# A change to a kernel

A Trainium2 kernel in Tile. Each change is traced through the code before it is run; then its result is given, and at the end why.

## The inputs

From the reference program:

~~~python
D_MODEL = 1024
BATCH = 1
SEQ = 256
DEPTH = 2
CHUNK = 64
N_META = 16
N_A_LAYERS = DEPTH // 2
N_B_LAYERS = DEPTH - N_A_LAYERS
D_RNN = 3 * D_MODEL // 2
N_LRU_BLOCKS = 16
LRU_BLOCK = D_RNN // N_LRU_BLOCKS
LRU_C = 8.0
CONV_A_WIDTH = 4
N_FOX_HEADS = 16
FOX_HEAD_DIM = D_MODEL // N_FOX_HEADS
Q_BLOCK = 128
D_FF = ((8 * D_MODEL // 3 + 255) // 256) * 256
CONV_F_WIDTH = 3
DN_ALPHA = (2 * DEPTH) ** 0.25
DN_BETA = (8 * DEPTH) ** -0.25
LN_EPS = 1e-5
D_FF_2 = 2752
HEAD_DIM = 64
HEAD_SLOTS = 16
NUM_BUCKETS = 32
T5_MAX_EXACT = 16
T5_MAX_DIST = 128
GATHER_Q_BLOCK = 32
RMS_EPS = 1e-6
NEG_INF = -1e30
MLA_HEADS = 8
MLA_NOPE = 64
MLA_ROPE = 32
MLA_V = 64
MLA_Q_LORA = 256
MLA_KV_LORA = 128
ROPE_THETA = 10000.0
NSA_HEADS = 8
NSA_GROUPS = 2
NSA_HPG = NSA_HEADS // NSA_GROUPS
NSA_CMP_LEN = 32
NSA_CMP_STRIDE = 16
NSA_CMP_HID = 256
NSA_SLC_BLOCK = 64
NSA_SLC_TOP = 8
NSA_WINDOW = 512
NSA_FORCED = 1e6
DIL_PAIRS = ((128, 1), (512, 4), (2048, 16))
DIL_HPG = 4
def setup_inputs(seed=0):
    out = dict(first_inputs(seed))
    for name, value in second_inputs(seed + 1).items():
        if name != "x":
            out[name + "_2"] = value
    return out
def setup_inputs(seed=0):
    import zlib
    import numpy as np
    out = dict(_drawn_inputs(seed))
    spreads = {}
    factors = {'a_conv_b': 2.803,
     'a_b_r': 8.0,
     'a_b_i': 8.0,
     'kv_f_b': 3.04,
     'f_conv_b': 6.01,
     'mla_q_norm_g_2': 8.0,
     'mla_kv_norm_g_2': 4.787,
     'mla_qk_g_2': 8.0,
     'nsa_cmp_pe_2': 3.775,
     'nsa_qk_g_2': 8.0,
     'dil_qk_g_2': 8.0,
     'moba_qk_g_2': 8.0}
    for name, (base, spread) in spreads.items():
        noise = np.random.default_rng([zlib.crc32(name.encode()), seed]).standard_normal(out[name].shape)
        drawn = base * np.exp(spread * noise) if base else spread * noise
        out[name] = jnp.asarray(drawn.astype(out[name].dtype))
    for name, factor in factors.items():
        out[name] = (out[name] * factor).astype(out[name].dtype)
    return out
~~~

## The kernel

This version passes the check below. Parts that the changes do not touch are left out, as marked.

~~~python
import math
import concourse.bass as bass
import concourse.tile as tile
from concourse import mybir
F32 = mybir.dt.float32
F32R = mybir.dt.float32r
AF = mybir.ActivationFunctionType
OP = mybir.AluOpType
AX = mybir.AxisListType
PSUM = bass.MemoryType.PSUM
DRAM = bass.MemoryType.DRAM
D = 1024
KC = 8
S = 256
NM = 16
L = S + NM
# ... lines 17 to 21 left out
class Kernel:
    def __init__(self, tc, a, out, dbg=None):
        self.tc, self.nc, self.a, self.out, self.dbg = tc, tc.nc, a, out, dbg
    def tile(self, shape, tag, dt=F32, bufs=None):
        self.n = getattr(self, "n", 0) + 1
        kw = {} if bufs is None else {"bufs": bufs}
        return self.sb.tile(list(shape), dt, tag=tag, name=f"{tag}_{self.n}", **kw)
    def psum(self, tag="s"):
        self.n = getattr(self, "n", 0) + 1
        return self.pp.tile([128, 512], F32, tag=tag, name=f"p{tag}_{self.n}")
    def big(self, i, shape, dt=F32):
        return self.tile(shape, f"B{i}", dt)
    def split(self, hi, lo, src, hi_eng="act", lo_eng="dve"):
        nc = self.nc
        if hi_eng == "act":
            nc.scalar.copy(hi, src)
        else:
            nc.vector.tensor_copy(hi, src)
        (nc.vector if lo_eng == "dve" else nc.gpsimd).tensor_sub(lo, src, hi)
    def mm3(self, ps, wh, wl, xh, xl, start, stop):
        mm = self.nc.tensor.matmul
        mm(ps, wh, xh, start=start, stop=False)
        mm(ps, wh, xl, start=False, stop=False)
        mm(ps, wl, xh, start=False, stop=stop)
    def raw(self, src, k, w):
# ... lines 47 to 50 left out
            t = self.tile([128, kn, w], "raw")
# ... lines 52 to 61 left out
        hi = self.tile([128, k, w], "wh", F32R)
        lo = self.tile([128, k, w], "wl", F32R)
# ... lines 64 to 78 left out
    def gemm_out(self, W, K, xs, epilogue, load=None, mid=None):
        nk = -(-K // 128)
        groups = [(k0, min(2, nk - k0)) for k0 in range(0, nk, 2)]
        for half in range(2):
            pss = [self.psum("g") for _ in range(4)]
            rawt = {}
            for k0, kn in groups:
# ... lines 86 to 88 left out
                    t = self.tile([128, 4, 512], "raw")
# ... lines 90 to 100 left out
                hi = self.tile([128, kn, 512], "wh", F32R)
                lo = self.tile([128, kn, 512], "wl", F32R)
# ... lines 103 to 105 left out
                if rows2 == 128:
                    self.split(hi, lo, rawt[:, q : q + kn, :])
                else:
                    if kn == 2:
                        self.split(hi[:, 0, :], lo[:, 0, :], rawt[:, q, :])
                    self.split(hi[:rows2, kn - 1, :], lo[:rows2, kn - 1, :], rawt[:rows2, q + kn - 1, :])
                last = k0 + kn == nk
                if half == 1 and k0 == 2:
                    if mid:
                        mid()
                    self.ada(self.plan["mid"])
                for m in range(4):
                    for j in range(kn):
                        k = k0 + j
                        rr = min(128, K - k * 128)
                        xh, xl = xs(k)
                        ms = slice(m * 128, m * 128 + 128)
                        self.mm3(
                            pss[m][:, : xh.shape[-1]], hi[:rr, j, ms], lo[:rr, j, ms], xh, xl, k == 0, k == nk - 1
                        )
                    if last:
                        epilogue(half * 4 + m, pss[m][:, : xh.shape[-1]])
# ... lines 128 to 145 stand in the diff
        self.xl = self.tile([128, KC, L], "xl", F32R, bufs=1)
    def out_norm(self, W, K, xs, hp, T, gcol, bcol, x0, last=False):
        nc = self.nc
        x = self.x[:, :, x0 : x0 + T]
        mm = nc.tensor.matmul
        e = lambda: self.tile([128, T], "e")
        st = {}
        def square(m):
            q = e()
            nc.scalar.activation(q, hp[:, m, :], AF.Square)
            return q
        def add(key, v, eng):
            if key in st:
                eng.tensor_add(st[key], st[key], v)
            else:
                st[key] = v
        def epi(m, ps):
            if m < 4:
                nc.vector.scalar_tensor_tensor(hp[:, m, :], x[:, m, :], ALPHA, ps, op0=OP.mult, op1=OP.add)
            else:
                nc.vector.tensor_add(hp[:, m, :], hp[:, m, :], ps)
                q = square(m)
                if m < 7:
                    add("S2", q, nc.gpsimd)
                else:
                    st["q"] = q
        def mid():
# ... lines 173 to 179 left out
            for c in range(4):
                nc.gpsimd.tensor_sub(hp[:, c, :], hp[:, c, :], k)
                add("S2", square(c), nc.gpsimd)
            st["S1"] = e()
            nc.gpsimd.tensor_add(st["S1"], hp[:, 0, :], hp[:, 1, :])
            add("S1", hp[:, 2, :], nc.gpsimd)
            add("S1", hp[:, 3, :], nc.gpsimd)
        self.gemm_out(W, K, xs, epi, mid=mid)
        mean = self.psum("s")[:, :T]
        mm(mean, self.onesD, st["S1"], start=True, stop=False)
        for c in range(4, 8):
            mm(mean, self.onesD, hp[:, c, :], start=False, stop=c == 7)
        ms = self.psum("s")[:, :T]
        mm(ms, self.onesD, st["S2"], start=True, stop=False)
        mm(ms, self.onesD, st["q"], start=False, stop=True)
        mb = e()
        nc.scalar.copy(mb, mean)
# ... lines 197 to 199 left out
        for c in range(KC):
            nc.gpsimd.tensor_sub(hp[:, c, :], hp[:, c, :], mb)
        r = self.rsqrt(v, self.eps_ln, 1e-5, T)
# ... lines 203 to 205 left out
        for c0 in range(0, KC, 2):
            for c in (c0, c0 + 1):
# ... lines 208 to 214 stand in the diff
                nc.vector.tensor_sub(xl[:, c, :], x[:, c, :], xh[:, c, :])
        self.ada(self.plan["ln"])
    def warm(self, src):
        t = self.tile([128, 1], "warm")
        self.nc.scalar.activation(t, src[:, 0:1], AF.Abs_reciprocal_sqrt, bias=self.eps_ln, scale=0.0)
    def rsqrt(self, v, eps_col, eps, T):
# ... lines 221 to 223 left out
        nc.scalar.activation(y, v, AF.Abs_reciprocal_sqrt, bias=eps_col, scale=1.0)
        nc.vector.scalar_tensor_tensor(t, v, eps, y, op0=OP.add, op1=OP.mult)
        nc.vector.scalar_tensor_tensor(t, t, -0.5, y, op0=OP.mult, op1=OP.mult)
        nc.vector.scalar_tensor_tensor(y, t, 1.5, y, op0=OP.add, op1=OP.mult)
        return y
    def load_x(self):
        nc, a = self.nc, self.a
        x0 = self.big(0, [128, D])
        x1 = self.big(1, [128, D])
        x2 = self.big(2, [16, D])
# ... lines 234 to 237 left out
        for c in range(KC):
# ... lines 239 to 242 left out
            self.transpose(ps[:, 256:272], x2[:, cs])
# ... lines 244 to 250 stand in the diff
        cb, br, bi, lam = (mc[:, 48 + 12 * i : 60 + 12 * i] for i in range(4))
        sp2 = self.tile([128, 12], "sp2", bufs=1)
# ... lines 253 to 258 left out
        nc.scalar.activation(e, e, AF.Exp, scale=-1.0)
# ... lines 260 to 264 left out
        p = self.atanh_series(s, [128, 12])
# ... lines 266 to 271 stand in the diff
        rec = [self.big(4, [128, 6, L]), self.big(5, [128, 6, L])]
        asum = self.big(2, [128, 6, L])
        tt = self.big(3, [128, 6, L])
        def rec_epi(i, ps):
            m = i - 12
            y = rec[m // 6][:, m % 6, :]
            nc.scalar.activation(y, ps, AF.Identity, bias=cb[:, m : m + 1], scale=cw(3, m))
            for j in (1, 2, 3):
                nc.vector.scalar_tensor_tensor(
                    y[:, j:], ps[:, : L - j], cw(3 - j, m), y[:, j:], op0=OP.mult, op1=OP.add
# ... lines 282 to 286 left out
        def load_bands(h):
            pieces = [(0, 0, 0, 96, 0), (96, 0, 1, 32, 0), (0, 1, 1, 64, 32), (64, 1, 2, 64, 0), (0, 2, 2, 32, 64), (32, 2, 3, 96, 0)]
            for b, w in zip(bands, (a["a_w_r"], a["a_w_i"])):
                for p0, kc, blk, n, r0 in pieces:
                    dst = b[p0 : p0 + n, :, :].rearrange("p (s k) c -> p s k c", k=3)[:, :, kc, blk * 96 : blk * 96 + 96]
                    src = w[0, h * 8 : h * 8 + 8].rearrange("(s b) r c -> r s b c", b=4)[r0 : r0 + n, :, blk, :]
                    nc.gpsimd.dma_start(dst, src)
        def gates(sb):
            h, s2 = sb // 2, sb % 2
            if s2 == 0:
                load_bands(h)
# ... lines 298 to 304 stand in the diff
                wh = self.tile([128, 2, nk, 128], "wh", F32R)
# ... lines 306 to 312 stand in the diff
                    ps = self.psum("g")[:, :L]
                    for j, k in enumerate(kl):
                        self.mm3(ps, wh[:, g, j, :], wl[:, g, j, :], rh[:, k, :], rl[:, k, :], j == 0, j == nk - 1)
                    o = self.tile([128, L], "e")
                    nc.scalar.activation(o, ps, AF.Tanh, bias=(hbr, hbi)[g][:, m : m + 1], scale=0.5)
                    th.append(o)
# ... lines 319 to 326 stand in the diff
            q = rec[h]
            for mm in range(6):
                A, t = asum[:, mm, :], tt[:, mm, :]
# ... lines 330 to 343 stand in the diff
        self.gemm_in(W, [(DR + c, w) for c, w in blocks], self.xh, self.xl, 0, L, rec_epi)
        g0, g1, g2 = self.big(0, [128, 8, L], F32R), self.big(1, [128, 8, L], F32R), self.big(6, [128, 8, L], F32R)
        def gs(k):
            if k < 8:
                return g0[:, k, :], g1[:, k, :]
# ... lines 349 to 355 stand in the diff
            nc.scalar.activation(y, ps, AF.Gelu_apprx_tanh)
            nc.gpsimd.tensor_mul(y, y, rec[m // 6][:, m % 6, :])
# ... lines 358 to 371 stand in the diff
        s2 = self.tile(shape, "m2", bufs=1)
        p = self.tile(shape, "m3", bufs=1)
        nc.vector.tensor_mul(s2, s, s)
        nc.vector.tensor_scalar_mul(p, s2, 1.0 / 15)
        for d in (13, 11, 9, 7, 5, 3):
            nc.vector.scalar_tensor_tensor(p, p, 1.0 / d, s2, op0=OP.add, op1=OP.mult)
        nc.vector.scalar_tensor_tensor(p, p, 1.0, s, op0=OP.add, op1=OP.mult)
        return p
    def conv_ffn(self, layer):
        nc, a = self.nc, self.a
        cols = self.col_f[layer]
        cw = lambda k, m: cols[k // 2][:, (k % 2) * 44 + m : (k % 2) * 44 + m + 1]
# ... lines 384 to 386 left out
        T = L if full else S
        N = n1 - n0
        gb = [self.big(i, [128, 8, T], F32R) for i in range(6)]
# ... lines 390 to 392 left out
        def conv(m, ps):
            y = self.tile([128, T], "e")
            if full:
                nc.scalar.activation(y, ps, AF.Identity, bias=cb(m), scale=cw(2, m))
                for j in (1, 2):
                    nc.vector.scalar_tensor_tensor(
                        y[:, j:], ps[:, : T - j], cw(2 - j, m), y[:, j:], op0=OP.mult, op1=OP.add
# ... lines 400 to 425 left out
        hp = self.big(6, [128, 8, T])
        ln = self.col_ln[:, 32 + layer * 8 : 56 + layer * 8]
        self.out_norm(a["f_w_out"][layer], DF1, gs, hp, T, ln[:, 0:8], ln[:, 16:24], L - T, not full)
    def fox(self):
# ... lines 430 to 436 left out
        O = self.big(4, [128, 8, 258])
        oh = self.big(5, [128, 8, 258], F32R)
        ol = self.big(6, [128, 8, 258], F32R)
# ... lines 440 to 448 left out
        ps = self.psum("s")
# ... lines 450 to 455 left out
        nc.scalar.activation(t, y, AF.Tanh, scale=0.5)
# ... lines 457 to 492 left out
        def vb(g):
# ... lines 494 to 503 left out
        for g in range(2):
# ... lines 505 to 508 left out
            jobs = []
# ... lines 510 to 522 left out
        hp = self.big(0, [128, 8, 258])
        ln = self.col_ln
# ... lines 525 to 532 left out
        ps = self.psum("s")
# ... lines 534 to 537 left out
        st = self.tile([32, 2], "st")
        self.softmax(pl, ps[:32, :16], maskL, st[:, 0:1], st[:, 1:2])
        nc.vector.tensor_scalar_mul(pl, pl, st[:, 1:2])
        ps = self.psum("s")
# ... lines 542 to 544 left out
        ps = self.psum("s")
# ... lines 546 to 549 left out
    def fox_pair(self, c, qT, kT, V, vbd, cr, eh, cmask, pmT, O):
        nc = self.nc
        ctx = {}
        def S(hh):
# ... lines 554 to 562 left out
            st = self.tile([128, 4], "st")
# ... lines 564 to 568 left out
        def F(hh):
# ... lines 570 to 577 left out
            if hh == 1:
                ps = self.psum("s")
                self.transpose(ps[:64, 0:128], ctx["PM"].rearrange("p a h k -> p (a h k)"))
                for i in range(2):
                    rr = slice(32 * i, 32 * i + 32)
                    nc.vector.tensor_copy(pmT[rr, 128 * i : 128 * i + 128], ps[rr, :128])
        def Vs():
            ps = self.psum("s")
            nc.tensor.matmul(ps[:, 0:256], vbd[:, c * 128 : c * 128 + 128], pmT, start=True, stop=False)
            for j in range(2):
                pt = ctx["pt", j]
                rr = slice(64 * j, 64 * j + 64)
# ... lines 590 to 602 left out
        nc.scalar.activation(P, P, AF.Exp, bias=mx, scale=-1.0, accum_out=rden)
        nc.vector.reciprocal(rden, rden)
    def ada(self, n):
        nc, a = self.nc, self.a
        for _ in range(min(n, 36 - self.ada_i)):
            l, b = divmod(self.ada_i, 18)
            self.ada_i += 1
            ps = self.psum("g")
            for k0 in range(0, KC, 4):
                t = self.tile([128, 4, 512], "raw")
                nc.sync.dma_start(
                    t,
                    a["ada_w_2"][l, k0 * 128 : (k0 + 4) * 128, b * 512 : b * 512 + 512].rearrange("(k p) c -> p k c", p=128),
                )
                for j in range(4):
                    nc.tensor.matmul(
                        ps[32 * j : 32 * j + 32, :],
                        self.cact[:, k0 + j : k0 + j + 1].to_broadcast([128, 32]),
                        t[:, j, :],
                        start=k0 == 0,
                        stop=k0 == 4,
                    )
            e = self.tile([128, 512], "p")
            nc.scalar.copy(e, ps)
            ps = self.psum("s")
            for j in range(4):
                self.transpose(ps[:, j * 128 : j * 128 + 128], e[:, j * 128 : j * 128 + 128])
            m = self.tile([128, 4], "ns")
            nc.vector.tensor_reduce(
                out=m, in_=ps.rearrange("p (j g r) -> p j g r", g=4, r=32)[:, :, :, 0], op=OP.add, axis=AX.X
            )
            nc.vector.tensor_add(self.mod[l][:, 4 * b : 4 * b + 4], m, self.col_ada[l][:, 4 * b : 4 * b + 4])
    def modulate(self, l, n):
# ... lines 636 to 638 left out
        mod = self.mod[l]
# ... lines 640 to 699 left out
                    hi = self.tile([128, KC, 128], "wh", F32R)
                    lo = self.tile([128, KC, 128], "wl", F32R)
# ... lines 702 to 728 left out
        ps = [self.psum("g")[:, :w] for _ in range(2)]
# ... lines 730 to 734 left out
                hi = self.tile([128, jn, w], "wh", F32R)
                lo = self.tile([128, jn, w], "wl", F32R)
# ... lines 737 to 752 left out
        nc.scalar.activation(y, st, AF.Abs_reciprocal_sqrt, bias=self.eps_rms, scale=1.0)
        nc.vector.scalar_tensor_tensor(t, st, 1e-6, y, op0=OP.add, op1=OP.mult)
        nc.vector.scalar_tensor_tensor(t, t, -0.5, y, op0=OP.mult, op1=OP.mult)
        nc.vector.scalar_tensor_tensor(st, t, 1.5, y, op0=OP.add, op1=OP.mult)
# ... lines 757 to 759 left out
        nc.scalar.activation(sq, x, AF.Square, scale=x.shape[2] ** -0.5)
        nc.vector.tensor_reduce(out=st, in_=sq, op=OP.add, axis=AX.X)
    def pipeline(self, jobs, fill=None):
        n = len(jobs)
        for i in range(-2, n + 3):
            for stage, at in ((0, i + 2), (1, i), (2, i - 2), (3, i - 3)):
                if 0 <= at < n and jobs[at][stage]:
                    jobs[at][stage]()
            if fill and 0 <= i < n:
                fill(i)
    def attn_probs(self, ps, b0, b1, gates=None):
        nc = self.nc
        P = self.tile([128, 384], "p")
        st = self.tile([128, 4], "st")
# ... lines 774 to 784 left out
        ps = self.psum("s")
# ... lines 786 to 790 left out
    def pv(self, ps, V0, V1, pt):
        mm = self.nc.tensor.matmul
        mm(ps[:, 0:128], V0, pt[:, 0:128], start=True, stop=True)
        mm(ps[:, 128:256], V0, pt[:, 128:256], start=True, stop=False)
        mm(ps[:, 128:256], V1, pt[:, 256:384], start=False, stop=True)
    def scores(self, qT, kT):
        ps = self.psum("s")
        mm = self.nc.tensor.matmul
        mm(ps[:, 0:128], qT[:, 0:128], kT[:, 0:128], start=True, stop=True)
        mm(ps[:, 128:384], qT[:, 128:256], kT, start=True, stop=True)
        return ps
    def even_mixer(self, l):
# ... lines 803 to 806 left out
        z = [self.big(0, [128, 1720]), self.big(1, [128, 1720])]
        xh, xl = self.xh, self.xl
        def block(c0, w):
            def epi(t, ps):
                nc.scalar.copy(z[t][:, c0 : c0 + w], ps)
            self.gemm_tm(W, KC, xh, xl, c0, w, epi)
        block(0, 416)
        st = []
        for t in range(2):
            s = self.tile([128, 3], "st0")
            junk = self.tile([128, 256], "e")
            nc.scalar.activation(junk, z[t][:, 0:256], AF.Square, scale=1.0 / 16, accum_out=s[:, 0:1])
            nc.scalar.activation(junk[:, :128], z[t][:, 256:384], AF.Square, scale=128**-0.5, accum_out=s[:, 1:2])
# ... lines 820 to 836 stand in the diff
            self.head_ms(s[:, 0:8], z[t][:, 416:928].rearrange("p (h d) -> p h d", d=64))
            self.head_ms(s[:, 8:10], z[t][:, 1184:1312].rearrange("p (h d) -> p h d", d=64))
# ... lines 839 to 845 stand in the diff
                nc.sync.dma_start(t, Wo[0:512, cs].rearrange("(k p) c -> p k c", p=128))
# ... lines 847 to 849 left out
        self.gemm_out(Wo, D, lambda k: (oh[:, k, :], ol[:, k, :]), self.residual(self.mod[l][:, 40:48]), rawload)
    def put_o(self, oh, ol, ps):
# ... lines 852 to 858 stand in the diff
        nc.gpsimd.dma_start(rope, a["const_rope"].rearrange("(t p) c -> p t c", p=128))
        gr = self.tile([128, 2, 32], "gr", bufs=1)
        g = a["mla_qk_g_2"][j]
        nc.gpsimd.dma_start(gr, bass.AP(tensor=g.tensor, offset=g.offset + 64, ap=[[0, 128], [96, 2], [1, 32]]))
        tab = self.tile([128, 2, 2, 2, 32], "m5", bufs=1)
        for t in range(2):
            for i in range(2):
                c, s = rope[:, t, 0:16], rope[:, t, 16:32]
                T = tab[:, t, i]
# ... lines 868 to 872 left out
        ps = [self.psum("s"), self.psum("s")]
# ... lines 874 to 880 left out
        ch = self.big(2, [128, 6, 256], F32R)
        for i in range(3):
            src = ps[i // 2][:, (i % 2) * 256 : (i % 2) * 256 + 256]
            f = self.tile([128, 256], "e")
# ... lines 885 to 893 stand in the diff
            return lambda t, ps: nc.scalar.copy(kv[:, t, c0 : c0 + w], ps)
        for c0, w in ((0, 512), (512, 256)):
# ... lines 896 to 901 stand in the diff
            k3 = kf[:, t, :].rearrange("p (h d) -> p h d", d=96)
# ... lines 903 to 911 left out
            self.rope(q3[:, :, 64:96], q3[:, :, 64:96], tab[:, t, 0], 8)
            kr = self.tile([128, 1, 32], "e")
# ... lines 914 to 921 stand in the diff
        nc.gpsimd.dma_start(cm, a["const_causal"])
        jobs = []
        for c in range(4):
            ctx = {}
            def Ts(c=c, ctx=ctx):
                for n, src, perm, gain in (("q", q, self.J, mc[0:96, 9:10]), ("k", kf, self.ident, None)):
                    ps = self.psum("s")
                    for i in range(2):
                        for t in range(2):
                            o = i * 256 + t * 128
                            nc.tensor.transpose(
                                ps[:96, o : o + 128], src[:, t, (2 * c + i) * 96 : (2 * c + i) * 96 + 96], perm
                            )
                    x = self.tile([96, 2, 256], "p")
                    xf = x.rearrange("p i n -> p (i n)")
                    if gain is not None:
                        nc.scalar.activation(xf, ps[:96, :], AF.Copy, scale=gain)
                    else:
                        nc.vector.tensor_copy(xf, ps[:96, :])
                    ctx[n] = x
            def Ss(i, c=c, ctx=ctx):
                ps = self.scores(ctx["q"][:, i, :], ctx["k"][:, i, :])
                ctx[i] = self.attn_probs(ps, cm[:, 128:256], cm)
            def Fs(i, c=c, ctx=ctx):
                ctx["pt", i] = self.flip_probs(ctx[i])
            def Vs(c=c, ctx=ctx):
                po = self.psum("s")
# ... lines 949 to 958 stand in the diff
        t2 = self.tile([128, h, 32], "e")
        b = lambda i, sl: tab[:, i, sl].unsqueeze(1).to_broadcast([128, h, sl.stop - sl.start])
# ... lines 961 to 965 left out
    def nsa_compress(self, j, z):
        nc, a = self.nc, self.a
        mc = self.col_misc
        con = self.tile([128, 264], "m2", bufs=1)
        nc.gpsimd.dma_start(con, a["const_nsa"])
        bd, sum2, valid = con[:32, 0:128], con[:, 128:192], con[:, 192:193]
        hid = self.psum("g")
        for i, zc in enumerate((928, 1056)):
# ... lines 974 to 989 left out
                t = self.tile([128, 8, 256], "raw")
# ... lines 991 to 1002 left out
        ps = self.psum("g")
# ... lines 1004 to 1006 left out
        nc.scalar.activation(hs.rearrange("p h n -> p (h n)"), ps[:, 0:128], AF.Silu)
        w2 = self.tile([128, 2, 2, 64], "m3", bufs=1)
        nc.gpsimd.dma_start(w2, a["nsa_cmp_w2_2"][j].rearrange("i (h p) d -> p i h d", p=128))
        ps = self.psum("g")
# ... lines 1011 to 1015 left out
        kv = self.tile([32, 2, 64], "e")
        nc.vector.tensor_copy(kv.rearrange("p i d -> p (i d)"), ps[:32, 0:128])
# ... lines 1018 to 1020 left out
        nc.scalar.activation(junk, kv[:, 0, :], AF.Square, scale=0.125, accum_out=s[:32])
        self.rsqrt_narrow(s)
        nc.vector.tensor_scalar_mul(kv[:, 0, :], kv[:, 0, :], s[:32])
        bd3 = bd.rearrange("p (g d) -> p g d", g=2)
        kb = self.tile([32, 2, 64], "e")
        nc.vector.tensor_mul(kb, bd3, kv[:, 0:1, :].to_broadcast([32, 2, 64]))
        vb = self.tile([32, 2, 64], "m4", bufs=1)
        nc.vector.tensor_mul(vb, bd3, kv[:, 1:2, :].to_broadcast([32, 2, 64]))
        ps = self.psum("g")
        self.transpose(ps[:, :32], kb.rearrange("p g d -> p (g d)"))
# ... lines 1031 to 1042 stand in the diff
            nc.vector.tensor_mul(
# ... lines 1044 to 1050 left out
            nc.scalar.activation(
                F[:, 0:4, t * 128 : t * 128 + 128], ps.rearrange("p (c n) -> p c n", c=4), AF.Copy, scale=mc[:, 3:4]
            )
            for i, (zc, sc) in enumerate(((1184, 8), (1440, 10))):
# ... lines 1055 to 1057 left out
        nc.vector.tensor_copy(F[:, 4:6, :], pk.rearrange("p (i n) -> p i n", i=2))
        gt = []
        for t in range(2):
            g = self.tile([128, 24], "gt0")
            nc.scalar.activation(g, z[t][:, 1696:1720], AF.Tanh, scale=0.5)
            nc.vector.tensor_scalar(g, g, 0.5, 0.5, op0=OP.mult, op1=OP.add)
            ps = self.psum("s")
            nc.tensor.matmul(ps[:, :24], self.J, g, start=True, stop=True)
# ... lines 1066 to 1072 stand in the diff
                nc.tensor.matmul(ps[:, o : o + 32], F[:, c, t * 128 : t * 128 + 128], kcb, start=True, stop=True)
# ... lines 1074 to 1084 left out
        nc.vector.tensor_reduce(out=s[:, 0, :], in_=lf, op=OP.min, axis=AX.X)
        nc.vector.tensor_sub(lf, lf, s[:, 0, :].unsqueeze(2).to_broadcast([128, 16, 16]))
        nc.scalar.activation(lf, lf, AF.Exp, scale=-1.0)
        nc.vector.tensor_reduce(out=s[:, 1, :], in_=lf, op=OP.add, axis=AX.X)
# ... lines 1089 to 1095 left out
        nc.vector.tensor_scalar_mul(s[:, 2, 0:8], s[:, 2, 0:8], valid)
# ... lines 1097 to 1109 stand in the diff
        mm = nc.tensor.matmul
        for c in range(4):
            ctx = {}
            for g in range(2):
                for b in range(2):
                    def Ss(c=c, g=g, b=b, ctx=ctx):
                        h = g * 4 + c
                        r = slice(64 * g, 64 * g + 64)
                        ps = self.scores(F[r, c, :], F[r, 4 + b, :])
# ... lines 1119 to 1122 left out
                    def Vs(c=c, g=g, b=b, ctx=ctx):
                        if g == 0 and b == 0:
                            ctx["po"] = self.psum("g")
                        po = ctx["po"]
                        o = po[64 * g : 64 * g + 64, 0:256]
                        pt = ctx["pt", g, b]
                        vs = slice((1312, 1568)[b] + 64 * g, (1312, 1568)[b] + 64 * g + 64)
                        mm(o, z[0][:, vs], pt[:, 0:256], start=b == 0, stop=False)
                        mm(o[:, 128:256], z[1][:, vs], pt[:, 256:384], start=False, stop=False)
                        if g == 1 and b == 1:
# ... lines 1133 to 1139 stand in the diff
        j = l // 2
        mc = self.col_misc
        v = self.big(0, [128, 2, 1024])
        qT = self.big(3, [128, 8, 256])
        kT = self.big(4, [128, 8, 256])
        T1 = self.big(5, [128, 8, 256])
        T2 = self.big(6, [128, 8, 256])
        O = self.big(1, [128, 4, S])
# ... lines 1148 to 1158 left out
        def flips(dst, cs, z, z0, perm, gain):
            for i, c in enumerate(cs):
# ... lines 1161 to 1165 left out
                if gain is not None:
                    nc.scalar.activation(dst[:, c, :], ps[:, 0:256], AF.Copy, scale=gain)
                else:
                    nc.vector.tensor_copy(dst[:, c, :], ps[:, 0:256])
        def block(src, done):
            z = [None, None]
            def epi(t, ps):
                z[t] = done(t, ps)
            self.gemm_tm(src, KC, xh, xl, 0, 384, epi)
            return z
        def qk(n):
# ... lines 1177 to 1210 left out
        jobs = []
        for pp in range(2):
# ... lines 1213 to 1220 left out
            def Vs(pp=pp, ctx=ctx):
                po = self.psum("s")
# ... lines 1223 to 1232 left out
    def dilated(self, pp, qT, kT, v, T1, T2, O):
# ... lines 1234 to 1240 left out
            P1 = self.tile([128, 3, 256], "wh")
# ... lines 1242 to 1264 left out
        po = self.psum("s")
        mm = nc.tensor.matmul
        for i in range(2):
            o = po[64 * i : 64 * i + 64, 0:256]
            for g in range(3):
                vs = slice(384 * pp + g * 128 + i * 64, 384 * pp + g * 128 + i * 64 + 64)
                pt = pts[i][g]
                if g == 0:
                    mm(o, v[:, 0, vs], pt[:, 0:256], start=True, stop=False)
                mm(o[:, 128:256], v[:, 1, vs], pt[:, 256:384], start=False, stop=False)
                if g > 0:
                    mm(o, v[:, 0, vs], pt[:, 0:256], start=False, stop=g == 2)
        nc.scalar.copy(O[:, pp, :], po[:, 0:256])
    def t5(self):
        nc, a = self.nc, self.a
        tab = self.tile([33, 16], "t5t", bufs=1)
        nc.gpsimd.memset(tab, 1.0)
        nc.gpsimd.dma_start(tab[0:32, :], a["t5_bias_2"])
        self.scr = self.dp.tile([20, 384], F32, name="t5scr")
        rows = [(8, 16, 0), (0, 4, 8), (4, 8, 12), (8, 12, 16)]
        for i, (h0, h1, s0) in enumerate(rows):
            oh = self.tile([33, 384], "p")
            nc.gpsimd.dma_start(oh, a["const_t5"][:, i * 384 : i * 384 + 384])
            ps = self.psum("s")
            nc.tensor.matmul(ps[:16, :384], tab, oh, start=True, stop=True)
            e = self.tile([16, 384], "p")
            nc.vector.tensor_copy(e, ps[:16, :384])
            nc.gpsimd.dma_start(self.scr[s0 : s0 + h1 - h0, :], e[h0:h1, :])
# ... lines 1293 to 1327 stand in the diff
            for h in range(2):
# ... lines 1329 to 1332 left out
                (nc.scalar.copy if h else nc.vector.tensor_copy)(o, ps)
                nc.sync.dma_start(self.out[0, t * 128 : t * 128 + 128, h * 512 : h * 512 + 512], o)
# ... lines 1335 to 1347 stand in the diff
        self.new_x()
# ... lines 1349 to 1374 stand in the diff
    def run(self, upto=99):
        tc, a = self.tc, self.a
        with (
            tc.tile_pool(name="sb", bufs=1) as self.sb,
            tc.tile_pool(name="ps", bufs=1, space=PSUM) as self.pp,
            tc.tile_pool(name="dram", bufs=1, space=DRAM) as self.dp,
        ):
            orig = self.tile
            bufs = {"raw": 5, "wh": 5, "wl": 5, "e": 9, "p": 5, "pt": 3, "st": 8, "G": 4, "ns": 8, "st0": 2, "st1": 4, "st4": 3, "st5": 3}
            pb = {"g": 4, "s": 4}
            def tile_(shape, tag, dt=F32, bufs_=None, **kw):
# ... lines 1386 to 1388 left out
                return orig(shape, tag, dt, b)
            self.tile = tile_
            self.n = 0
            self.plan = {
# ... lines 1393 to 1400 stand in the diff
                self.n += 1
                return self.pp.tile([128, 512], F32, tag="p" + tag, name=f"p{tag}_{self.n}", bufs=pb[tag])
            self.psum = psum
# ... lines 1404 to 1410 stand in the diff
            self.conv_ffn(0)
# ... lines 1412 to 1414 left out
            self.fox()
# ... lines 1416 to 1512 left out
~~~

## The check

Each version is built for the chip and then run in the instruction-level simulator with its race detector on. The run must end, and the outputs must be finite and agree with the reference within bounds. A version can fail by a data race, a semaphore race, a deadlock, NaN or inf, wrong values, a read of memory that it has not written, or a refusal by the build. The simulator fills memory that was never written with NaN and refuses most reads of bytes that still belong to an earlier tile. Tile gives a tile its slot at its first write; tiles of one tag take their slots in the order in which the code first writes them, while other ready work may be reordered; a deadlock over slots is found when the kernel is built.

## Change 1, to the kernel above

~~~diff
--- before.py
+++ after.py
@@ -128,18 +128,17 @@
     def transpose(self, dst, src):
         p = src.shape[0]
         self.nc.tensor.transpose(dst, src, self.ident[:p, :p])
-    def columns(self, name, pieces, eng=None):
-        nc = self.nc
-        n = sum(p.shape[0] for p in pieces)
-        st = self.tile([128, 128], "e")
+    def stage(self, st, pieces, eng=None):
         r = 0
         for p in pieces:
-            (eng or nc.scalar).dma_start(st[r : r + p.shape[0], :], p)
+            (eng or self.nc.gpsimd).dma_start(st[r : r + p.shape[0], :], p)
             r += p.shape[0]
+        return r
+    def columns(self, name, st, n):
         ps = self.psum("s")
         self.transpose(ps[:, :n], st[:n, :])
         t = self.tile([128, n], "col_" + name, bufs=1)
-        nc.vector.tensor_copy(t, ps[:, :n])
+        self.nc.vector.tensor_copy(t, ps[:, :n])
         return t
     def new_x(self):
         self.xh = self.tile([128, KC, L], "xh", F32R, bufs=1)
@@ -208,7 +207,7 @@
                 nc.vector.tensor_mul(hp[:, c, :], hp[:, c, :], r)
                 g, b = gcol[:, c : c + 1], bcol[:, c : c + 1]
                 if last:
-                    nc.scalar.activation(x[:, c, :], hp[:, c, :], AF.Identity, bias=b, scale=g)
+                    nc.vector.tensor_scalar(x[:, c, :], hp[:, c, :], g, b, op0=OP.mult, op1=OP.add)
                     continue
                 nc.scalar.activation(xh[:, c, :], hp[:, c, :], AF.Identity, bias=b, scale=g)
                 nc.vector.tensor_scalar(x[:, c, :], hp[:, c, :], g, b, op0=OP.mult, op1=OP.add)
@@ -244,7 +243,7 @@
             nc.scalar.copy(self.xh[:, c, :], ps[:, :L])
             nc.vector.tensor_copy(self.x[:, c, :], ps[:, :L])
             nc.vector.tensor_sub(self.xl[:, c, :], self.x[:, c, :], self.xh[:, c, :])
-    def recurrent(self, hook):
+    def recurrent(self):
         nc, a = self.nc, self.a
         mc = self.col_mix
         cw = lambda k, m: mc[:, k * 12 + m : k * 12 + m + 1]
@@ -266,6 +265,8 @@
         nc.vector.tensor_scalar(den, lam, -1.0, 0.0, op0=OP.mult, op1=OP.max)
         nc.vector.scalar_tensor_tensor(p, p, 2.0, den, op0=OP.mult, op1=OP.add)
         nc.vector.tensor_scalar_mul(sp2, p, 2.0)
+        msp2 = self.tile([128, 12], "msp2", bufs=1)
+        nc.vector.tensor_scalar_mul(msp2, p, -4.0)
         bands = [self.big(0, [128, 6, 384]), self.big(1, [128, 6, 384])]
         for b in bands:
             nc.gpsimd.memset(b, 0.0)
@@ -298,7 +299,7 @@
             src = rec[h][:, s2 * 3 : s2 * 3 + 3, :]
             rhl = self.big(6, [128, 2, 3, L], F32R)
             rh, rl = rhl[:, 0], rhl[:, 1]
-            self.split(rh, rl, src)
+            self.split(rh, rl, src, lo_eng="pool")
             for mc_ in range(3):
                 kl = [(0, 1), (0, 1, 2), (1, 2)][mc_]
                 nk = len(kl)
@@ -306,7 +307,7 @@
                 wl = self.tile([128, 2, nk, 128], "wl", F32R)
                 for g in range(2):
                     raw = bands[g][:, s2 * 3 + kl[0] : s2 * 3 + kl[0] + nk, mc_ * 128 : mc_ * 128 + 128]
-                    self.split(wh[:, g], wl[:, g], raw)
+                    self.split(wh[:, g], wl[:, g], raw, lo_eng="pool")
                 m = sb * 3 + mc_
                 th = []
                 for g in range(2):
@@ -319,8 +320,8 @@
                 mm = m % 6
                 sp = sp2[:, m : m + 1]
                 nc.scalar.activation(tt[:, mm, :], th[0], AF.Tanh, bias=sp, scale=sp)
-                nc.vector.tensor_scalar_add(th[0], th[0], 1.0)
-                nc.scalar.activation(asum[:, mm, :], th[0], AF.Exp, scale=self.msp4(sp2)[:, m : m + 1])
+                msp = msp2[:, m : m + 1]
+                nc.scalar.activation(asum[:, mm, :], th[0], AF.Exp, bias=msp, scale=msp)
                 rc = rec[h][:, mm, :]
                 nc.vector.scalar_tensor_tensor(rc, th[1], 1.0, rc, op0=OP.add, op1=OP.mult)
         def lru(h):
@@ -330,14 +331,14 @@
                 w = self.tile([128, L], "e")
                 nc.vector.tensor_scalar_add(A, A, 1.0)
                 nc.vector.scalar_tensor_tensor(w, t, 1.0, A, op0=OP.add, op1=OP.mult)
-                nc.vector.tensor_scalar(w, w, -0.5, 2.0, op0=OP.mult, op1=OP.add)
+                nc.gpsimd.tensor_scalar(w, w, -0.5, 2.0, op0=OP.mult, op1=OP.add)
                 nc.gpsimd.tensor_mul(A, A, w)
             nc.scalar.activation(tt, tt, AF.Sqrt)
             for mm in range(6):
                 A, t = asum[:, mm, :], tt[:, mm, :]
                 nc.gpsimd.tensor_mul(t, t, A)
                 nc.vector.scalar_tensor_tensor(t, t, 0.5, q[:, mm, :], op0=OP.mult, op1=OP.mult)
-                nc.vector.tensor_scalar_add(A, A, -1.0)
+                nc.gpsimd.tensor_scalar_add(A, A, -1.0)
                 nc.vector.tensor_tensor_scan(q[:, mm, :], A, t, 0.0, OP.mult, OP.add)
         W = a["a_w_in"][0]
         blocks = [(0, 128), (128, 128), (256, 256), (512, 512), (1024, 512)]
@@ -349,7 +350,6 @@
             return g2[:, k - 8, :], g2[:, k - 4, :]
         def gate_epi(m, ps):
             if m == 1:
-                hook()
                 gates(3)
                 lru(1)
             y = self.tile([128, L], "e")
@@ -358,14 +358,10 @@
             hi, lo = gs(m)
             self.split(hi, lo, y)
         self.gemm_in(W, [(i * 512, 512) for i in range(3)], self.xh, self.xl, 0, L, gate_epi)
+        self.finish_columns()
         ln = self.col_ln
         hp = self.big(2, [128, 8, L])
         self.out_norm(a["a_w_out"][0], DR, gs, hp, L, ln[:, 0:8], ln[:, 16:24], 0)
-    def msp4(self, sp2):
-        if not hasattr(self, "_msp"):
-            self._msp = self.tile([128, 12], "msp", bufs=1)
-            self.nc.vector.tensor_scalar_mul(self._msp, sp2, -2.0)
-        return self._msp
     def atanh_series(self, s, shape):
         nc = self.nc
         n = [0]
@@ -820,17 +816,15 @@
             nc.scalar.activation(junk[:, :32], z[t][:, 384:416], AF.Square, scale=32**-0.5, accum_out=s[:, 2:3])
             self.rsqrt_narrow(s)
             st.append(s)
-        q, kf, kv = self.mla_prep(j, z, st)
-        O = self.big(6, [128, 4, S])
-        self.mla_attn(q, kf, kv, O)
+        ch, tab = self.mla_low(j, z, st)
         block(928, 512)
+        q, kv = self.mla_up(j, ch)
+        block(416, 512)
+        kf, spare = self.mla_norm(z, st, q, kv, tab)
         cmp = self.nsa_compress(j, z)
-        block(416, 512)
         block(1440, 280)
         oh = self.tile([128, KC, S], "xh", F32R)
         ol = self.tile([128, KC, S], "xl", F32R)
-        for c in range(4):
-            self.split(oh[:, c, :], ol[:, c, :], O[:, c, :], lo_eng="pool")
         st = []
         for t in range(2):
             s = self.tile([128, 12], "st1")
@@ -839,7 +833,9 @@
             self.head_ms(s[:, 10:12], z[t][:, 1440:1568].rearrange("p (h d) -> p h d", d=64))
             self.rsqrt_narrow(s)
             st.append(s)
-        self.nsa(z, st, oh, ol, *cmp)
+        self.pipeline(
+            self.mla_jobs(q, kf, kv, oh, ol) + self.nsa_jobs(z, st, oh, ol, *cmp, spare), lambda i: self.ada(self.plan["even"][i])
+        )
         Wo = a["ev_w_out_2"][j]
         def rawload(t, k0, nfull, cs):
             if k0 < 4:
@@ -852,7 +848,7 @@
         o = self.tile([128, S], "e")
         self.nc.vector.tensor_copy(o, ps)
         self.split(oh, ol, o, lo_eng="pool")
-    def mla_prep(self, j, z, st):
+    def mla_low(self, j, z, st):
         nc, a = self.nc, self.a
         mc = self.col_misc
         rope = self.tile([128, 2, 32], "rope", bufs=1)
@@ -885,9 +881,11 @@
             nc.scalar.activation(ch[:, i, :], src, AF.Copy, scale=mc[:, i : i + 1])
             nc.vector.tensor_scalar_mul(f, src, mc[:, i : i + 1])
             nc.vector.tensor_sub(ch[:, 3 + i, :], f, ch[:, i, :])
+        return ch, tab
+    def mla_up(self, j, ch):
+        nc, a = self.nc, self.a
         q = self.big(3, [128, 2, 768])
         kv = self.big(4, [128, 2, 1024])
-        kf = self.big(5, [128, 2, 768])
         def q_epi(c0, w):
             return lambda t, ps: nc.scalar.copy(q[:, t, c0 : c0 + w], ps)
         def kv_epi(c0, w):
@@ -896,6 +894,11 @@
             self.gemm_tm(a["mla_w_uq_2"][j], 2, ch[:, 0:2], ch[:, 3:5], c0, w, q_epi(c0, w))
         for c0, w in ((0, 512), (512, 512)):
             self.gemm_tm(a["mla_w_ukv_2"][j], 1, ch[:, 2:3], ch[:, 5:6], c0, w, kv_epi(c0, w))
+        return q, kv
+    def mla_norm(self, z, st, q, kv, tab):
+        nc = self.nc
+        B5 = self.big(5, [128, 2048])
+        kf = B5[:, :1536].rearrange("p (t c) -> p t c", t=2)
         for t in range(2):
             q3 = q[:, t, :].rearrange("p (h d) -> p h d", d=96)
             kv3 = kv[:, t, :].rearrange("p (h d) -> p h d", d=128)
@@ -914,8 +917,8 @@
             nc.vector.tensor_scalar_mul(kr[:, 0, :], z[t][:, 384:416], st[t][:, 2:3])
             self.rope(kr, kr, tab[:, t, 1], 1)
             nc.gpsimd.tensor_copy(k3[:, :, 64:96], kr.to_broadcast([128, 8, 32]))
-        return q, kf, kv
-    def mla_attn(self, q, kf, kv, O):
+        return kf, B5[:, 1536:]
+    def mla_jobs(self, q, kf, kv, oh, ol):
         nc, a = self.nc, self.a
         mc = self.col_misc
         cm = self.tile([128, 256], "m1", bufs=1)
@@ -949,10 +952,10 @@
                 for i in range(2):
                     v = slice((2 * c + i) * 128 + 64, (2 * c + i) * 128 + 128)
                     self.pv(po[64 * i : 64 * i + 64, 0:256], kv[:, 0, v], kv[:, 1, v], ctx["pt", i])
-                nc.scalar.copy(O[:, c, :], po[:, 0:256])
+                self.put_o(oh[:, c, :], ol[:, c, :], po[:, 0:256])
             for i in range(2):
                 jobs.append((None if i else Ts, lambda i=i, f=Ss: f(i), lambda i=i, f=Fs: f(i), Vs if i else None))
-        self.pipeline(jobs)
+        return jobs
     def rope(self, out, x, tab, h):
         nc = self.nc
         t1 = self.tile([128, h, 32], "e")
@@ -1031,12 +1034,13 @@
         kcb = self.tile([128, 32], "kcb")
         nc.vector.tensor_copy(kcb, ps[:, :32])
         return kcb, vb, valid
-    def nsa(self, z, st, oh, ol, kcb, vb, valid):
+    def nsa_jobs(self, z, st, oh, ol, kcb, vb, valid, spare):
         nc, a = self.nc, self.a
         mc = self.col_misc
         T = self.big(2, [128, 8, 256])
         nc.sync.dma_start(T, self.toeplitz(0, 8))
-        F = self.big(6, [128, 6, 256])
+        B6 = self.big(6, [128, 2048])
+        F = B6[:, :1536].rearrange("p (i n) -> p i n", i=6)
         pk = self.psum("s")
         for t in range(2):
             y = self.tile([128, 512], "p")
@@ -1066,7 +1070,7 @@
             g = self.tile([128, 24], f"gt{t}1")
             nc.vector.tensor_copy(g, ps[:, :24])
             gt.append(g)
-        ps = self.psum("s")
+        ps = self.psum("g")
         for t in range(2):
             for c in range(4):
                 o = (t * 4 + c) * 32
@@ -1097,13 +1101,13 @@
         nc.vector.tensor_mul(lf, lf, s[:, 2, :].unsqueeze(2).to_broadcast([128, 16, 16]))
         pct = []
         for c2 in range(2):
-            ps = self.psum("s")
+            ps = self.psum("g")
             for cc in range(2):
                 for t in range(2):
                     src = lc[:, t, 2 * c2 + cc].rearrange("p g n -> p (g n)")
                     o = cc * 256 + t * 128
                     nc.tensor.transpose(ps[:32, o : o + 128], src, self.J)
-            pc = self.tile([32, 512], "p")
+            pc = (spare, B6[:, 1536:])[c2][:32]
             nc.vector.tensor_copy(pc, ps[:32, :])
             pct += [pc[:, 0:256], pc[:, 256:512]]
         jobs = []
@@ -1133,7 +1137,7 @@
                             mm(po[:, 0:256], vb.rearrange("p g d -> p (g d)"), pct[c], start=False, stop=True)
                             self.put_o(oh[:, 4 + c, :], ol[:, 4 + c, :], po[:, 0:256])
                     jobs.append((None, Ss, Fs, Vs))
-        self.pipeline(jobs, lambda i: self.ada(self.plan["nsa"][i]))
+        return jobs
     def odd_mixer(self, l):
         nc, a = self.nc, self.a
         self.modulate(l, 1)
@@ -1293,35 +1297,6 @@
     def toeplitz(self, h0, n):
         s = self.scr
         return bass.AP(tensor=s.tensor, offset=s.offset + h0 * 384, ap=[[1, 128], [384, n], [1, 256]])
-    def columns2(self):
-        nc, a = self.nc, self.a
-        st = self.tile([128, 128], "e")
-        nc.gpsimd.memset(st, 1.0)
-        r = lambda ap: ap.rearrange("(c p) -> c p", p=128)
-        d = nc.scalar.dma_start
-        d(st[0:2, :], r(a["mla_q_norm_g_2"][0]))
-        d(st[2:3, :], a["mla_kv_norm_g_2"])
-        for i, n in enumerate(("nsa_qk_g_2", "dil_qk_g_2", "moba_qk_g_2")):
-            for h in range(2):
-                d(st[3 + 2 * i : 5 + 2 * i, 64 * h : 64 * h + 64], a[n][0])
-        d(st[9:11, 0:64], a["mla_qk_g_2"][0, :, 0:64])
-        d(st[11:43, :], a["nsa_cmp_pe_2"][0].rearrange("i (k l) d -> (i k) (l d)", l=2))
-        d(st[43:51, :], a["c_2"].rearrange("o (c p) -> (o c) p", p=128))
-        ps = self.psum("s")
-        self.transpose(ps[:, :51], st[:51, :])
-        t = self.tile([128, 51], "col_misc", bufs=1)
-        nc.vector.tensor_copy(t, ps[:, :51])
-        for i in (3, 5, 7):
-            nc.vector.scalar_tensor_tensor(t[:, i : i + 1], t[:, i : i + 1], -0.125, t[:, i + 1 : i + 2], op0=OP.mult, op1=OP.mult)
-        nc.vector.scalar_tensor_tensor(t[:, 9:10], t[:, 9:10], -(96**-0.5), t[:, 10:11], op0=OP.mult, op1=OP.mult)
-        self.col_misc = t
-        self.cact = self.tile([128, 8], "cact", bufs=1)
-        nc.scalar.activation(self.cact, t[:, 43:51], AF.Silu)
-        self.col_ada = [
-            self.columns(f"ada{l}", [a["ada_b_2"][l].rearrange("(c p) -> c p", p=128)]) for l in range(2)
-        ]
-        self.mod = [self.tile([128, 72], f"mod{l}", bufs=1) for l in range(2)]
-        self.ada_i = 0
     def store(self):
         nc = self.nc
         for t in range(2):
@@ -1335,13 +1310,15 @@
     def setup(self):
         nc, a = self.nc, self.a
         con = self.tile([128, 256], "con", bufs=1)
-        nc.sync.dma_start(con, a["const_ident"])
+        nc.scalar.dma_start(con, a["const_ident"])
         self.ident, self.J = con[:, 0:128], con[:, 128:256]
         self.onesD = self.tile([128, 128], "onesD", bufs=1)
         nc.vector.memset(self.onesD, 1.0 / D)
         self.eps_ln = self.tile([128, 2], "eps", bufs=1)
         nc.vector.memset(self.eps_ln[:, 0:1], 1e-5)
         nc.vector.memset(self.eps_ln[:, 1:2], 1e-6)
+        t = self.tile([128, 1], "warm")
+        nc.scalar.activation(t, self.eps_ln[:, 0:1], AF.Tanh)
         self.eps_rms = self.eps_ln[:, 1:2]
         self.eps_ln = self.eps_ln[:, 0:1]
         self.x = self.tile([128, KC, L], "x", bufs=1)
@@ -1349,26 +1326,51 @@
     def load_columns(self):
         a = self.a
         r = lambda ap: ap.rearrange("(c p) -> c p", p=128)
-        self.col_mix = self.columns(
-            "mix",
+        rr = lambda n: a[n].rearrange("l (c p) -> (l c) p", p=128)
+        st = self.tile([128, 128], "e")
+        n = self.stage(
+            st,
             [a["a_conv_w"][0].rearrange("k (c p) -> (k c) p", p=128)]
             + [r(a[n][0]) for n in ("a_conv_b", "a_b_r", "a_b_i", "a_lambda")],
         )
-        rr = lambda n: a[n].rearrange("l (c p) -> (l c) p", p=128)
-        self.col_ln = self.columns(
-            "ln",
-            [rr("ln1_g"), rr("ln1_b"), rr("ln2_g"), rr("ln2_b")]
-            + [a["norm_g_2"].rearrange("l n (c p) -> (l n c) p", p=128)],
-        )
-        self.col_f = []
+        self.col_mix = self.columns("mix", st, n)
+        sa, sb = (self.tile([128, 4, 128], "p") for _ in range(2))
+        self.staged = []
+        def put(dst, name, pieces):
+            self.staged.append((name, dst, self.stage(dst, pieces)))
+        put(sa[:, 0], "ln", [rr(n) for n in ("ln1_g", "ln1_b", "ln2_g", "ln2_b")] + [a["norm_g_2"].rearrange("l n (c p) -> (l n c) p", p=128)])
         for l in range(2):
             cw = a["f_conv_w"][l].rearrange("k (c p) -> (k c) p", p=128)
-            self.col_f.append(
-                [
-                    self.columns(f"f{l}a", [cw[0:88]]),
-                    self.columns(f"f{l}b", [cw[88:132], r(a["f_conv_b"][l])]),
-                ]
-            )
+            put((sa, sb)[l][:, 1], f"f{l}a", [cw[0:88]])
+            put((sa, sb)[l][:, 2], f"f{l}b", [cw[88:132], r(a["f_conv_b"][l])])
+        for l in range(2):
+            put((sa, sb)[l][:, 3], f"ada{l}", [r(a["ada_b_2"][l])])
+        misc = sb[:, 0]
+        self.nc.gpsimd.memset(misc, 1.0)
+        d = self.nc.gpsimd.dma_start
+        d(misc[0:2, :], r(a["mla_q_norm_g_2"][0]))
+        d(misc[2:3, :], a["mla_kv_norm_g_2"])
+        for i, n in enumerate(("nsa_qk_g_2", "dil_qk_g_2", "moba_qk_g_2")):
+            for h in range(2):
+                d(misc[3 + 2 * i : 5 + 2 * i, 64 * h : 64 * h + 64], a[n][0])
+        d(misc[9:11, 0:64], a["mla_qk_g_2"][0, :, 0:64])
+        d(misc[11:43, :], a["nsa_cmp_pe_2"][0].rearrange("i (k l) d -> (i k) (l d)", l=2))
+        d(misc[43:51, :], a["c_2"].rearrange("o (c p) -> (o c) p", p=128))
+        self.staged.append(("misc", misc, 51))
+    def finish_columns(self):
+        nc = self.nc
+        col = {name: self.columns(name, st, n) for name, st, n in self.staged}
+        self.col_ln = col["ln"]
+        self.col_f = [[col[f"f{l}a"], col[f"f{l}b"]] for l in range(2)]
+        self.col_ada = [col[f"ada{l}"] for l in range(2)]
+        t = self.col_misc = col["misc"]
+        for i in (3, 5, 7):
+            nc.vector.scalar_tensor_tensor(t[:, i : i + 1], t[:, i : i + 1], -0.125, t[:, i + 1 : i + 2], op0=OP.mult, op1=OP.mult)
+        nc.vector.scalar_tensor_tensor(t[:, 9:10], t[:, 9:10], -(96**-0.5), t[:, 10:11], op0=OP.mult, op1=OP.mult)
+        self.cact = self.tile([128, 8], "cact", bufs=1)
+        nc.scalar.activation(self.cact, t[:, 43:51], AF.Silu)
+        self.mod = [self.tile([128, 72], f"mod{l}", bufs=1) for l in range(2)]
+        self.ada_i = 0
     def dump(self, name, x, sl=slice(None)):
         if self.dbg and name in self.dbg and name != "out":
             self.nc.sync.dma_start(self.dbg[name].rearrange("(c p) t -> p c t", p=128), x)
@@ -1393,8 +1395,8 @@
                 "ln": 1,
                 "rms": 1,
                 "mid": 1,
-                "fox": [1] * 8,
-                "nsa": [0, 1] * 8,
+                "fox": [0, 1] * 4,
+                "even": [0, 0, 1] * 8,
                 "moba": [0, 1, 0, 1],
             }
             def psum(tag="s"):
@@ -1404,7 +1406,7 @@
             self.setup()
             self.load_x()
             self.load_columns()
-            self.recurrent(self.columns2)
+            self.recurrent()
             self.dump("h1", self.x)
             if upto <= 1:
                 return
~~~

### Trace

1. Hunks in order.
- `columns` splits into `stage` (DMAs into a given tile, GpSimd queue by default) and `columns` (one "s" bank, transpose, copy).
- `out_norm`, last case: ScalarE Identity becomes a VectorE `tensor_scalar`.
- `recurrent` loses its hook and gains the `msp2` tile. Three elementwise groups move to GpSimd. `finish_columns` runs after the gate GEMM.
- `even_mixer` is reordered: `mla_low`, block 928, `mla_up`, block 416, `mla_norm`, compress, block 1440. The MLA output buffer in B6 goes, and MLA results pass through `put_o` into `oh`, `ol`.
- MLA jobs and NSA jobs share one `pipeline`, with the fill `self.ada(self.plan["even"][i])`.
- `nsa_jobs`: three PSUM tiles move from "s" to "g". The two `pc` tiles move from "p" to the tails of B5 and B6.
- `columns2` is removed. `load_columns` stages into two "p" tiles. `setup` gains a warm tile and moves the constant DMA to ScalarE.
- The plan: "fox" becomes `[0, 1] * 4`, and "nsa" becomes "even" `[0, 0, 1] * 8`.

2. Does the new Exp compute the same value? Before: `sp2 = 2p`, `_msp = -2*sp2 = -4p`, applied to `th+1`. Now `msp2 = -4p` is both scale and bias: `-4p*th - 4p`. These are equal. `p` is complete before `msp2` reads it, and `th[0]` has no later reader that needs the added 1.

3. Are the GpSimd operands legal? `rl`, `wl`, `w` and `A` are SBUF tiles, and the split sources `rec` and `bands` are SBUF. The Trainium skill's PSUM page bars GpSimd from PSUM. In `put_o` the PSUM source is first copied by `tensor_copy(o, ps)`, so the pool subtraction sees only SBUF. Legal.

4. Is every staged row written? `stage` fills rows 0 to n-1, and `columns` transposes `st[:n, :]`. The misc block is memset to 1.0 and then filled to row 51. Regions: `sa[:,0]` ln; `[:,1]`, `[:,2]` f0a, f0b; `[:,3]` ada0; `sb[:,0]` misc; `sb[:,1..3]` f1a, f1b, ada1. None overlap. `col_ln` is first used after `finish_columns`. The two "p" slots are held until then, leaving three.

5. Shapes in the shared tails: `B5[:, :1536]` is kf, 2 x 768. `B5[:, 1536:]` is 512 wide, and `[:32]` gives the former [32, 512] `pc`. B6 likewise holds F, 6 x 256, plus 512. Each `pc` is written by `tensor_copy` before `pct` is read. The job count is 4*2 + 4*2*2 = 24, and the plan has 24 entries.

6. Does `ada` still produce enough columns? The fox pipeline now gives 4 blocks instead of 8. The calls around "rms" and in `modulate` are left out, so this stays undecided and carries no weight.

7. The merged pipeline now runs `ada` between MLA jobs, where the old call was `self.pipeline(jobs)` without a fill. `ada` takes `e = self.tile([128, 512], "p")`, then `ps = self.psum("s")`, which its transposes of `e` first write. MLA also takes "p" for `x` (q and k, two per c) and for `P` in `attn_probs`. Can five "p" slots, a to e, and four "s" banks hold that in code order?

8. Run by hand. Job 2c holds `Ts`; jobs 2c and 2c+1 hold `Ss`. At step i, stage 0 serves job i+2, stage 1 job i, stage 2 job i-2, stage 3 job i-3.
- i = -2: Ts of c=0: xq0 in a, xk0 in b.
- i = 0: Ts of c=1: xq1 in c, xk1 in d. Ss of job 0: P0 in e. All five are taken. `plan["even"][0]` is 0.
- i = 1: Ss of job 1: its score matmuls are the last readers of xq0 and xk0, so a and b come free. P1 in a. Plan entry 0.
- i = 2: Ts of c=2: xq2 in b. xk2 waits; F of job 0 flips P0 and frees e, so xk2 takes e. The "s" order so far is q bank, k bank, score bank 2, flip bank 0; four banks suffice for that.
- Still i = 2: Ss of job 2 wants P2. Holders: a=P1, b=xq2, c=xq1, d=xk1, e=xk2. P2 must wait.
- End of i = 2: plan entry 2 is 1, so `ada(1)` emits its "p" tile `e` and then its "s" bank.

9. Who can free a slot for P2?
- P1 is freed by F of job 1, at i = 3, whose flip first needs an "s" bank.
- xq1 and xk1 are freed by the scores of job 3, at i = 3, which need an "s" bank.
- xq2 and xk2 are freed by the scores of job 5, later still.

Each of these banks comes after `ada`'s transpose bank in "s" order. Tiles of one tag are first written in code order, so none may be written before `ada`'s transposes. Those transposes read `e`, which needs a "p" slot and comes after P2 in "p" order. The cycle: P2 needs a slot from job 3's scores or job 1's flip; these need `ada`'s "s" bank first; it needs `e`; `e` needs P2 first.

10. Could reordering of ready work break it? The scores of job 3 are otherwise ready, since xq1 and xk1 are written, but their bank is behind `ada`'s in the tag order. A free bank does not help, because the order and not the count blocks it. Is `ada` really active there? It stops only at 36 blocks. The printed calls before this point are `out_norm`'s mid and ln three or four times, four in fox and a few for the second model, about 15, so it emits a block.

11. Did the earlier arrangement avoid this? Without the fill, job 3's scores take the next "s" bank at once, free c and d, and P2 proceeds. The old NSA fill ran beside jobs with no `x` tiles, so "p" held at most three P tiles, two `pc` tiles and `ada`'s `e`; the oldest P could be flipped ahead of that fill. The `pc` move relieves NSA but is not enough for steps 0 to 7 of MLA.

12. Remaining: "pt" at the MLA to NSA boundary. At step 10 pt6, pt7 and pt8 are live, three of three, and Vs of job 7 frees two. That closes. T in B2 follows the last reads of `ch` in `mla_up`.

13. Weighing: arithmetic, staging and operands hold. The slot cycle at i = 2 follows from counts alone and from printed lines, on every schedule that keeps the tag order, and it would be met while the kernel is built. An `ada` shortage, if there is one, would come later. The forecast is a deadlock over the "p" and "s" slots.

Verdict before the run: it deadlocks (chance of passing: 6 in 100).

### Result

The version deadlocked.

~~~text
DeadlockException: Deadlock detected!
Tile B6_2589_17631 (needed by I-17634, InstDMACopy from kernel.py::1153) is waiting for a slot of tag 'B6' of pool 'sb' (bufs=1); all of that tag's slots are held by B6_1746_11962.
Tile p_1782_12111 (needed by I-12113, InstCustomDveAnt from kernel.py::596) is waiting for a slot of tag 'p' of pool 'sb' (bufs=5); all of that tag's slots are held by p_1768_12059, p_1770_12066, p_1775_12084, p_1778_12099, p_1780_12106.
Tile raw_1908_12613 (needed by I-12614, InstDMACopy from kernel.py::609) is waiting for a slot of tag 'raw' of pool 'sb' (bufs=5); all of that tag's slots are held by raw_1863_12429, raw_1864_12435, raw_1885_12520, raw_1886_12526, raw_1907_12607.
If the tiles on a line above must be live at the same time, raise bufs= for their tag or give some of them another tag.
  line 1511, in kernel: with tile.TileContext(nc) as tc:
~~~

## Trying a fix

Steps 8 and 9 found this. The message's p_1782 is P2. Its holders p_1768 and p_1770 are xq1 and xk1, p_1775 is P1, p_1778 and p_1780 are xq2 and xk2. The waits for raw_1908 and B6_2589 follow from it. A repair must keep `ada` out of steps where a P tile waits on later scores.

~~~diff
--- before.py
+++ after.py
@@ -1397,5 +1397,5 @@
                 "mid": 1,
                 "fox": [0, 1] * 4,
-                "even": [0, 0, 1] * 8,
+                "even": [0, 0, 0, 1, 0, 1] * 4,
                 "moba": [0, 1, 0, 1],
             }
~~~

The fill now runs at steps 3, 5, 9, 11, 15, 17, 21 and 23. At 3 and 5 the job's scores have freed the older pair of `x` tiles and its flip one P. Two x tiles, two P tiles and `e` then make exactly five. NSA steps hold no `x`. Eight blocks, 24 entries and the space total are unchanged. The risk is a hidden fault: a shortage of `ada` blocks after the shorter fox plan, or a later slot cycle. Chance of passing: 79 in 100.

The patched version passed the check.

The pass confirms that moving the fill of step 2 to step 3, with those of steps 8, 14 and 20 also one step later, ends the slot cycle; it was not run on a chip. The patch cures it and keeps eight blocks, two beside the MLA jobs; it gives up the change's even spacing. The cause's "must keep `ada` out" is too strong: a tag of its own for `e` would also break the cycle, if room is made in the pool for its 2,048 bytes a partition. That the `raw` and `B6` waits follow is likely, not printed.

## Why change 1 failed

The rule that decides the case is the check's own: tiles of one tag are first written in code order. One fill takes a `"p"` slot and then an `"s"` bank, so it ties the two orders together. At `i = 2` the fill's `e` stands behind P2, and every return of one of the five `"p"` slots held against P2 needs an `"s"` bank that comes later than the fill's. The message names no `"s"` bank, so that link is traced, not printed.

The earlier kernel called `self.pipeline(jobs)` for these jobs without a fill.

On a chip. The build stops while the instructions are being ordered, so no program exists and nothing reaches a chip.

The trace in hindsight. The forecast was right, and steps 8 and 9 decided it.

Step 11 is false where it says that `"p"` held "at most three P tiles, two `pc` tiles and `ada`'s `e`": that is six tiles, and `"p": 5` allows five. The steps that led to the cycle do not use that sum.

Step 10's "about 15" rests on left-out calls. The result settles the doubt: a `raw` tile waits at the `ada` load, so blocks were still being emitted. Step 6 stays open for the failing build, which never ran; the patched version keeps the same fox plan and the same eight blocks in "even", and it passed.

To carry over. When a fill that takes slots of two tags is put between the jobs of a pipeline, list the holders of each tag at each step where the fill runs, and check that a slot the fill waits for, directly or through an earlier tile of its tag, is not released only by instructions whose own tile comes after the fill's in the other tag.
